# A change to a kernel

A Trainium2 kernel in Tile for eight cores. Each change is traced through the code before it is run; then its result is given, and at the end why.

## The inputs

From the reference program:

~~~python
D_MODEL = 1024
BATCH = 1
SEQ = 512
DEPTH = 1
PLE_DIM = 256
ROPE_THETA = 500000.0
EPS = 1e-6
NEG_INF = -1e30
MIX_WIDTH = D_MODEL
MLA_V_DIM = 64
MLA_NOPE_DIM = 64
MLA_ROPE_DIM = 32
MLA_QK_DIM = MLA_NOPE_DIM + MLA_ROPE_DIM
MLA_WIDTH = MIX_WIDTH // 2
MLA_HEADS = MLA_WIDTH // MLA_V_DIM
MLA_Q_RANK = 3 * D_MODEL // 8
MLA_KV_RANK = 4 * MLA_V_DIM
Q_BLOCK = 128
DIL_HEAD_DIM = 64
DIL_WIDTH = MIX_WIDTH - MLA_WIDTH
DIL_HEADS = DIL_WIDTH // DIL_HEAD_DIM
DIL_ROT_DIM = DIL_HEAD_DIM // 4
DIL_PATTERNS = ((128, 1), (512, 4), (2048, 16))
IN_SPLITS = (MLA_Q_RANK, MLA_KV_RANK, MLA_ROPE_DIM, DIL_WIDTH, DIL_WIDTH, DIL_WIDTH)
IN_WIDTH = sum(IN_SPLITS)
PEER_KEYS = 128
PEER_EXPERTS = PEER_KEYS * PEER_KEYS
PEER_HEADS = 8
PEER_QDIM = 128
PEER_HALF = PEER_QDIM // 2
PEER_TOPK = 16
PEER_CHUNK = 128
kernel_name = "hybrid_mla_dilswa_peer_encoder"
_first_inputs = setup_float32
_narrow_inputs = setup_float32
~~~

The reference program's inputs, by name, type and shape, before any split over the cores:

~~~text
x: bfloat16 [1, 512, 1024]
p: bfloat16 [1, 1, 512, 256]
g_mix: bfloat16 [1, 1024]
w_in: bfloat16 [1, 1024, 2208]
g_cq: bfloat16 [1, 384]
w_uq: bfloat16 [1, 384, 768]
g_ckv: bfloat16 [1, 256]
w_ukv: bfloat16 [1, 256, 1024]
g_out_mla: bfloat16 [1, 512]
g_out_dil: bfloat16 [1, 512]
w_out: bfloat16 [1, 1024, 1024]
g_ffn: bfloat16 [1, 1024]
w_peer_q: bfloat16 [1, 1024, 1024]
peer_keys1: bfloat16 [1, 128, 64]
peer_keys2: bfloat16 [1, 128, 64]
peer_u: bfloat16 [1, 16384, 1024]
peer_v: bfloat16 [1, 16384, 1024]
g_ple: bfloat16 [1, 1024]
w_ple_gate: bfloat16 [1, 1024, 1024]
w_ple_proj: bfloat16 [1, 256, 1024]
g_final: bfloat16 [1024]
~~~

## The kernel

This version passes the check below. Parts that the changes do not touch are left out, as marked.

~~~python
import numpy as np
import ml_dtypes
import concourse.bass as bass
from concourse import mybir
BF = mybir.dt.bfloat16
HF = mybir.dt.float16
F32 = mybir.dt.float32
I32 = mybir.dt.int32
ACT = mybir.ActivationFunctionType
ALU = mybir.AluOpType
AX = mybir.AxisListType
EPS = 1e-6
ALL = ("core_a", "core_b", "hbm")
GROUPS = [list(range(8))]
NEG = -30000.0
def input_shard_spec():
    return {
        "x": (None, ALL, None),
        "w_uq": (None, None, ALL),
        "w_ukv": (None, None, ALL),
        "w_peer_q": (None, None, ALL),
        "peer_u": (None, ALL, None),
        "peer_v": (None, ALL, None),
        "p": (None, None, ALL, None),
    }
def _mult(d):
    d = np.abs(d)
    c = (d <= 64).astype(np.float32)
    c += ((d % 4 == 0) & (d <= 256)).astype(np.float32)
    c += (d % 16 == 0).astype(np.float32)
    return c
def _rope_t(seq, rot):
    inv = 500000.0 ** (-np.arange(0, rot, 2, dtype=np.float32) / rot)
    ang = (np.arange(seq, dtype=np.float32)[:, None] * inv[None, :].astype(np.float32)).T
    c, s = np.cos(ang), np.sin(ang)
    return np.concatenate([c, c], 0), np.concatenate([-s, s], 0)
def kernel(tc, ins, outs):
    nc = tc.nc
    out = outs[0]
    bf = ml_dtypes.bfloat16
    pidx = np.arange(128)
    def pack(parts):
        cols, offs, o = [], {}, 0
        for nm, a in parts:
            a = np.ascontiguousarray(a).view(np.uint16).reshape(128, -1)
            cols.append(a)
            offs[nm] = (o, o + a.shape[1])
            o += a.shape[1]
        return np.concatenate(cols, 1).view(bf), offs, o
    pm = np.zeros((128, 96), np.float16)
    pd = np.zeros((128, 128), np.float16)
    for j in range(32):
        pm[64 + (j + 16) % 32, 64 + j] = 1
    for b0 in (0, 64):
        for j in range(16):
            pd[b0 + (j + 8) % 16, b0 + j] = 1
    ca, offa, na = pack([("identh", np.eye(128, dtype=np.float16)), ("ident", np.eye(128, dtype=bf)), ("pd", pd), ("pm", pm)])
    ca_d = nc.inline_tensor(ca, name="c_a")
    dd = np.arange(7)
    tb = _mult(128 * (dd[None, :, None] - 3) + pidx[None, None, :] - pidx[:, None, None])
    cm, sm = _rope_t(512, 32)
    cd, sd = _rope_t(512, 16)
    qs = 96.0 ** -0.5
    rm_d = nc.inline_tensor(np.concatenate([cm * qs, sm * qs], 1).astype(np.float16), name="c_rm")
    rd = np.concatenate([cd, sd], 1)
    rd_d = nc.inline_tensor(np.stack([rd * 0.125, rd]).astype(np.float16), name="c_rd")
    tb = tb.reshape(128, 896)
    nb = 896
    cn_d = nc.inline_tensor(np.where(tb == 0, NEG, np.log(np.maximum(tb, 1.0))).astype(np.float16), name="c_n")
    blocks = [(0, 1, 16), (1, 1, 8), (2, 2, 5), (4, 4, 3), (8, 8, 1)]
    code = np.concatenate(
        [((a + np.arange(n1))[:, None] * 16 + np.arange(n2)[None, :]).ravel() for a, n1, n2 in blocks])
    NCAND = code.size
    sel = (pidx[:, None] % 16 == np.arange(16)[None, :]).astype(bf)
    cc_, offc, ncol = pack([("code", np.tile(code.astype(np.int32), (128, 1))),
                            ("sel", sel)])
    cc_d = nc.inline_tensor(cc_, name="c_c")
    ropeo = np.stack([np.concatenate([cm[:, 64 * c:64 * c + 64], sm[:, 64 * c:64 * c + 64]], 1) for c in range(8)])
    ropeo_d = nc.inline_tensor(ropeo.astype(np.float32), name="c_ro")
    x, w_in, out_t = ins["x"], ins["w_in"], out
    order = {mybir.EngineType.PE, mybir.EngineType.Activation, mybir.EngineType.DVE}
    with (tc.sbuf_pool(name="cst", bufs=1) as cp, tc.psum_pool(name="psum", bufs=1) as pp,
          tc.manual_schedule(engines=order)):
        nc.scalar.preload_act_table_set("natural_log_exp_and_others")
        SYNC = mybir.DependencyInfo(mybir.DependencyClass.Sync, mybir.DependencyReason.SCHED_ONLY)
        def ps(shape, dt, tag, name):
            return pp.tile(shape, dt, tag=tag, bufs={"mm": 4, "tr": 2, "u": 2}[tag], name=name)
        uT = cp.tile([128, 16, 8, 128], BF, name="uT", tag="uT")
        vsb = cp.tile([128, 16, 1024], BF, name="vsb")
        wq = cp.tile([128, 8, 128], BF, name="wq")
        wpl = cp.tile([128, 8, 1024], BF, name="wpl")
        cat = cp.tile([128, na], BF, name="cat")
        cct = cp.tile([128, ncol], BF, name="cct")
        gmix = cp.tile([128, 8], F32, name="gmix")
        gcol = cp.tile([128, 37], F32, name="gcol")
        hT = cp.tile([128, 8, 64], F32, name="hT")
        xnT = cp.tile([128, 8, 64], HF, name="xnT")
        pproj = cp.tile([128, 8, 64], F32, name="pproj")
        halves = cp.tile([128, 128], BF, name="halves")
        ones = cp.tile([128, 128], BF, name="ones")
        iotaM = cp.tile([128, 128, 16], BF, name="iotaM")
        iotai = cp.tile([128, 128], I32, name="iotai")
        iotar = cp.tile([128, 16, 16], BF, name="iotar")
        epst = cp.tile([128, 4], F32, name="epst")
        one = cp.tile([128, 1], F32, name="one")
        nc.vector.memset(one[:], 1.0)
        EPSC = {1024: 0, 384: 1, 256: 2, 512: 3}
        for n, c in EPSC.items():
            nc.vector.memset(epst[:, c:c + 1], n * EPS)
        def a_(nm, dt=BF):
            o0, o1 = offa[nm]
            return cat[:, o0:o1].bitcast(dt) if dt != BF else cat[:, o0:o1]
        def c_(nm, dt=BF):
            o0, o1 = offc[nm]
            return cct[:, o0:o1].bitcast(dt) if dt != BF else cct[:, o0:o1]
        def stat_r(dst, parts, n, ssp, nm):
            for i, (lh, a) in enumerate(parts):
                nc.tensor.matmul(ssp, lhsT=lh, rhs=a, start=(i == 0), stop=(i == len(parts) - 1))
            nc.scalar.activation(dst, ssp, ACT.Ln, bias=epst[:, EPSC[n]:EPSC[n] + 1])
            nc.scalar.activation(dst, dst, ACT.Exp, scale=-0.5)
        def bc(ap, k):
            return ap.unsqueeze(1).broadcast_to([128, k, ap.shape[-1]])
        def gb(cols, t):
            return cols.unsqueeze(2).broadcast_to([128, cols.shape[-1], t])
        with tc.sbuf_pool(name="front", bufs=1) as fp:
            xo = fp.tile([64, 1024], BF, name="xo")
            nc.sync.dma_start(out=xo[:], in_=x[0, :, :])
            growa = fp.tile([8, 128], BF, name="growa")
            nc.scalar.dma_start(out=growa[:], in_=ins["g_mix"][0, :].rearrange("(k p) -> k p", p=128))
            growc = fp.tile([5, 128], BF, name="growc")
            nc.sync.dma_start(out=cat[:], in_=ca_d[:, :])
            wc = fp.tile([128, 8, 672], BF, name="wc")
            wcl = [nc.sync.dma_start(
                out=wc[:, 2 * q:2 * q + 2, :],
                in_=w_in[0, 256 * q:256 * q + 256, 0:672].rearrange("(k p) c -> p k c", p=128)) for q in range(4)]
            pid = nc.scalar.partition_id()
            wd = fp.tile([128, 8, 192], BF, name="wd")
            def load_d(s):
                return nc.scalar.dma_start(
                    out=wd[:, :, 64 * s:64 * s + 64],
                    in_=w_in[0, :, bass.ds(pid * 64 + (672 + 512 * s), 64)].rearrange("(k p) c -> p k c", p=128))
            load_d(0)
            load_d(1)
            ropeo_t = fp.tile([96, 128], F32, name="ropeo_t")
            nc.scalar.dma_start(out=ropeo_t[64:96, :], in_=ropeo_d[bass.ds(pid, 1), :, :].rearrange("a p c -> (a p) c"))
            for o0, o1, nm in ((0, 3, "g_cq"), (3, 5, "g_ckv")):
                nc.scalar.dma_start(out=growc[o0:o1, :], in_=ins[nm][0, :].rearrange("(k p) -> k p", p=128))
            grow = fp.tile([32, 128], BF, name="grow")
            G_FFN, G_PLE, G_FIN, G_CQ, G_CKV, G_OUT = 0, 8, 16, 24, 27, 29
            bg = []
            def bload(o, i):
                d = nc.sync.dma_start(out=o, in_=i)
                if len(bg) >= 4:
                    tc.add_manual_dep(d.ins, bg[-4].ins.name, SYNC, reason="few loads in flight")
                bg.append(d)
            def gload(o, nm, p):
                nc.sync.dma_start(out=o, in_=(ins[nm][0, :] if nm != "g_final" else ins[nm][:]).rearrange(
                    "(k p) -> k p", p=p))
            dcs = fp.tile([128, 2, 512], HF, name="dcs")
            rms = fp.tile([96, 2, 512], HF, name="rms")
            nc.gpsimd.memset(dcs[0:64, 0, :], 0.125)
            nc.gpsimd.memset(dcs[64:128, 0, :], 1.0)
            nc.gpsimd.memset(dcs[:, 1, :], 0.0)
            wcl.append(nc.sync.dma_start(out=dcs[0:16, :, :].rearrange("p a c -> p (a c)"), in_=rd_d[0, :, :]))
            wcl.append(nc.sync.dma_start(out=dcs[64:80, :, :].rearrange("p a c -> p (a c)"), in_=rd_d[1, :, :]))
            tbneg = fp.tile([128, nb], HF, name="tbneg")
            bload(tbneg[:], cn_d[:, :])
            wcl.append(bg[-1])
            wuq = fp.tile([128, 3, 96], BF, name="wuq")
            bload(wuq[:], ins["w_uq"][0, :, :].rearrange("(k p) c -> p k c", p=128))
            wcl.append(bg[-1])
            wur = fp.tile([128, 3, 96], BF, name="wur")
            nc.vector.memset(wur[:, :, 0:64], 0.0)
            wukv = fp.tile([128, 2, 128], BF, name="wukv")
            bload(wukv[:], ins["w_ukv"][0, :, :].rearrange("(k p) c -> p k c", p=128))
            wcl.append(bg[-1])
            wcl.append(nc.sync.dma_start(out=rms[64:96, :, :].rearrange("p a c -> p (a c)"), in_=rm_d[:, :]))
            gload(grow[24:32, 0:64], "g_out_mla", 64)
            gload(grow[24:32, 64:128], "g_out_dil", 64)
            gload(grow[0:8, :], "g_ffn", 128)
            gload(grow[8:16, :], "g_ple", 128)
            gload(grow[16:24, :], "g_final", 128)
            wout = fp.tile([128, 8, 1024], BF, name="wout")
            pu, pv = ins["peer_u"], ins["peer_v"]
            def load_u(e):
                bload(vsb[:, e, :], pu[0, 128 * e:128 * e + 128, :])
            load_u(0)
            load_u(1)
            load_u(2)
            after_c = len(bg)
            for e in range(3, 7):
                load_u(e)
            for hf in range(2):
                for r4 in range(2):
                    b0 = 512 * hf + 256 * r4
                    bload(wout[64 * hf:64 * hf + 64, 4 * r4:4 * r4 + 4, :],
                          ins["w_out"][0, b0:b0 + 256, :].rearrange("(r p) f -> p r f", p=64))
            for e in range(7, 10):
                load_u(e)
            after_o = len(bg)
            for e in range(10, 16):
                load_u(e)
            kk = cp.tile([128, 128], BF, name="kk")
            bload(kk[:, 0:64], ins["peer_keys1"][0, :, :])
# ... lines 205 to 208 left out
            identf = cp.tile([128, 128], F32, name="identf")
# ... lines 210 to 213 left out
            dum = cp.tile([128, 512], BF, name="dum")
            nc.gpsimd.memset(dum[:], 0.0)
            def warm(n, tag="u"):
                w = ps([128, 512], F32, tag, f"warm{len(warmed)}")
                warmed.append(w)
                for _ in range(n):
                    nc.tensor.matmul(w[:], lhsT=ones[:], rhs=dum[:], start=True, stop=True)
            warmed = []
            csend = fp.tile([128, 6, 64], HF, name="csend")
            nc.vector.memset(csend[:, 5, :], 0.0)
            vd = fp.tile([128, 4, 128], HF, name="vd")
            nc.vector.memset(vd[:, :, 0:64], 1.0)
            vm = fp.tile([128, 4, 128], HF, name="vm")
# ... lines 227 to 233 left out
            sq = fp.tile([128, 8, 64], BF, tag="sq", bufs=2, name="sq0")
            xraw = fp.tile([128, 8, 64], BF, name="xraw")
            nc.vector.tensor_copy(xraw[:], tp[:])
            nc.vector.tensor_tensor(sq[:], xraw[:], xraw[:], ALU.mult)
            xg = fp.tile([128, 8, 64], F32, tag="xg", bufs=2, name="xg0")
            nc.vector.tensor_tensor(xg[:], xraw[:], gb(gmix[:], 64), ALU.mult)
            r0 = fp.tile([128, 64], F32, name="r0")
            ssp = ps([128, 64], F32, "u", "ss0")
            stat_r(r0[:], [(ones[:], sq[:, k, :]) for k in range(8)], 1024, ssp[:], "0")
            xoT = fp.tile([128, 8, 64], HF, name="xoT")
            X0 = cp.tile([128, 8, 8, 64], HF, name="X0", tag="XT")
            for n in range(2):
                ks = slice(4 * n, 4 * n + 4)
                xodone = nc.vector.tensor_tensor(xoT[:, ks, :], xg[:, ks, :], bc(r0[:], 4), ALU.mult)
                with tc.collective(replica_groups=GROUPS, shared_outs=[X0[:, ks, :, :]], sems=1, stream="xo"[n]) as cc:
                    inc = cc.remote_dma_broadcast_einops(
                        X0[:, ks, :, :], xoT[:, ks, :], remote_sem=cc.sems[0], repeat="R p k f -> S p k R f")
                    cc.wait_inc(cc.sems[0], inc, acquire=[X0[:, ks, :, :]])
            for d in wcl[3:] + bg[3:after_c]:
                tc.add_manual_dep(d.ins, xodone.ins.name, SYNC, reason="behind the broadcast of x")
            NOSYNC = mybir.DependencyInfo(mybir.DependencyClass.NoSync, mybir.DependencyReason.SCHED_ONLY)
            for d in wcl[4:] + bg[3:after_c]:
                tc.add_manual_dep(d.ins, wcl[3].ins.name, NOSYNC, reason="behind the last of wc")
            for d in bg[3:after_c]:
                tc.add_manual_dep(d.ins, wcl[5].ins.name, NOSYNC, reason="behind the tables")
# ... lines 259 to 264 left out
            osend = fp.tile([128, 512], HF, name="osend")
            class Head:
                pass
            def head(masked, nm):
                hd = Head()
                hd.masked, hd.nm = masked, nm
                hd.PT = fp.tile([128, 4, 4, 128], HF, name="PT" + nm)
                hd.P, hd.d, hd.O = {}, {}, {}
                return hd
            def score(hd, i):
                S = ps([128, 512], F32, "mm", f"S{hd.nm}{i}")
                nc.tensor.matmul(S[:], lhsT=hd.q[:, 128 * i:128 * i + 128], rhs=hd.k[:, :], start=True,
                                 stop=not hd.masked)
                if hd.masked:
                    nc.tensor.matmul(S[:], lhsT=identh, rhs=tbneg[:, 128 * (3 - i):128 * (3 - i) + 512],
                                     start=False, stop=True)
                exps(hd, i, S)
            def exps(hd, i, S):
                m = fp.tile([128, 1], F32, tag="m", name=f"m{hd.nm}{i}", bufs=4)
                nc.vector.tensor_reduce(m[:], S[:], AX.X, ALU.max, negate=True)
                P = fp.tile([128, 512], HF, tag="P", name=f"P{hd.nm}{i}", bufs=4)
                if hd.masked:
                    nc.scalar.activation(P[:], S[:], ACT.Exp, bias=m[:])
                else:
                    d = fp.tile([128, 1], F32, tag="d", name=f"d{hd.nm}{i}", bufs=4)
                    nc.scalar.activation(P[:], S[:], ACT.Exp, bias=m[:], accum_out=d[:])
                    hd.d[i] = d
                hd.P[i] = P
            def scale(hd, i):
                d, P = hd.d[i], hd.P[i]
                nc.vector.reciprocal(d[:], d[:])
                nc.vector.tensor_scalar(P[:], P[:], d[:], None, ALU.mult)
            def turn(hd, i):
                pt = ps([128, 4, 128], HF, "tr", f"pt{hd.nm}{i}")
                for kt in range(4):
                    nc.tensor.transpose(pt[:, 3 - kt, :], hd.P[i][:, 128 * kt:128 * kt + 128], identh)
                if i in ((1, 3) if hd.masked else (2,)):
                    nc.scalar.copy(hd.PT[:, :, i, :], pt[:])
                else:
                    nc.vector.tensor_copy(hd.PT[:, :, i, :], pt[:])
            def gather(hd, i):
                if i % 2 == 0:
                    hd.O[i // 2] = ps([128, 2, 128], F32, "u" if hd.masked else "mm", f"O{hd.nm}{i}")
                for kt in range(4):
                    nc.tensor.matmul(hd.O[i // 2][:, i % 2, :], lhsT=hd.v[:, kt, :], rhs=hd.PT[:, 3 - kt, i, :],
                                     start=(kt == 0), stop=(kt == 3))
            def denom(hd, osl, dsl):
                hd.rec = fp.tile([128, 2, 256], F32, name="rec" + hd.nm, tag="r" + hd.nm)
                for n in range(2):
                    nc.scalar.activation(hd.rec[osl, n, :].rearrange("p (a b) -> p a b", a=2), hd.O[n][dsl, :, :], ACT.Ln)
                nc.scalar.activation(hd.rec[osl, :, :], hd.rec[osl, :, :], ACT.Exp, scale=-1.0)
            def settle(hd, osl):
                for n in range(2):
                    nc.vector.tensor_tensor(
                        osend[osl, 256 * n:256 * n + 256].rearrange("p (a b) -> p a b", a=2), hd.O[n][osl, :, :],
                        hd.rec[osl, n, :].rearrange("p (a b) -> p a b", a=2), ALU.mult)
            tpus = {}
            def turn_u(e, act=False, tag=None):
                tpu = ps([128, 8, 128], BF, "u" if tag is None else tag, f"tpu{e}")
                for k in range(8):
                    nc.tensor.transpose(tpu[:, k, :], vsb[:, e, 128 * k:128 * k + 128], ident)
                if act is None:
                    tpus[e] = tpu
                else:
                    evac_u(e, tpu, act)
            def evac_u(e, tpu, act):
                if act:
                    nc.scalar.copy(uT[:, e, :, :], tpu[:])
                else:
                    nc.vector.tensor_scalar(uT[:, e, :, :].bitcast(I32), tpu[:].bitcast(I32), 0, None, ALU.bitwise_or)
            D, M = head(True, "d"), head(False, "m")
# ... lines 336 to 341 left out
            nc.tensor.transpose(gps2[:], grow[:], ident[0:32, 0:32])
            for o0, o1, p0, n in ((0, 24, 0, 1024), (29, 37, 24, 512)):
                nc.vector.tensor_scalar(gcol[:, o0:o1], gps2[:, p0:p0 + o1 - o0], float(n) ** 0.5, None, ALU.mult)
            qks = fp.tile([128, 512], HF, name="qks")
            nc.scalar.copy(qks[:], qkp[:])
            load_d(2)
            vps = ps([128, 4, 64], F32, "mm", "vdps")
            def vproj(i):
                for k in range(8):
                    nc.tensor.matmul(vps[:, i, :], lhsT=X0[:, k, 2 * i:2 * i + 2, :].rearrange("p a b -> p (a b)"),
                                     rhs=wd[:, k, 128:192], start=(k == 0), stop=(k == 7))
            gpc = ps([128, 37], BF, "u", "gpsc")
            nc.tensor.transpose(gpc[:, 0:5], growc[:], ident[0:5, 0:5])
            for o0, o1, n in ((24, 27, 384), (27, 29, 256)):
                nc.vector.tensor_scalar(gcol[:, o0:o1], gpc[:, o0 - 24:o1 - 24], float(n) ** 0.5, None, ALU.mult)
            qkr = ps([128, 512], F32, "mm", "qkr")
            nc.tensor.matmul(qkr[:], lhsT=a_("pd", HF), rhs=qks[:], start=True, stop=True)
            ra = fp.tile([128, 512], HF, tag="ra", name="ra_d")
            rb = fp.tile([128, 512], HF, tag="rb", name="rb_d")
            nc.vector.tensor_tensor(ra[:], qks[:], dcs[:, 0, :], ALU.mult)
            nc.vector.tensor_tensor(rb[:], qkr[:], dcs[:, 1, :], ALU.mult)
            D.q = fp.tile([64, 512], HF, name="qdT")
            D.k = fp.tile([64, 512], HF, name="kdT")
# ... lines 365 to 377 left out
            def hd_mm(w, o):
                for k in range(3):
                    nc.tensor.matmul(o[:], lhsT=w[:, k, :], rhs=C[:, k, :, :].rearrange("p a b -> p (a b)"),
                                     start=(k == 0), stop=(k == 2))
            def mla_q():
# ... lines 383 to 385 left out
                M.q = fp.tile([96, 512], HF, name="qmT")
                M.k = fp.tile([96, 512], HF, name="kmT")
                ram = fp.tile([128, 512], HF, name="ra_m", tag="rm")
                rbm = fp.tile([128, 512], HF, name="rb_m", tag="rmb")
# ... lines 390 to 394 left out
                nc.vector.tensor_tensor(rbm[64:96, :], qmr[64:96, :], rms[64:96, 1, :], ALU.mult)
                return ram, rbm
            def mla_k(ram, rbm):
                kps = ps([64, 512], F32, "mm", "kps")
                for k in range(2):
                    nc.tensor.matmul(kps[:], lhsT=wukv[:, k, 0:64],
                                     rhs=C[:, 3 + k, :, :].rearrange("p a b -> p (a b)"), start=(k == 0), stop=(k == 1))
                nc.vector.tensor_tensor(M.q[64:96, :], ram[64:96, :], rbm[64:96, :], ALU.add)
                nc.scalar.copy(M.k[0:64, :], kps[:])
                nc.vector.tensor_copy(M.k[64:96, :].rearrange("p (a b) -> p a b", a=8), C[64:96, 5, :, :])
            def mla_v():
                vpm = ps([128, 4, 64], F32, "tr", "vmps")
                for i in range(4):
                    for k in range(2):
                        nc.tensor.matmul(vpm[:, i, :],
                                         lhsT=C[:, 3 + k, 2 * i:2 * i + 2, :].rearrange("p a b -> p (a b)"),
                                         rhs=wukv[:, k, 64:128], start=(k == 0), stop=(k == 1))
                nc.scalar.copy(vm[:, :, 0:64], vpm[:])
            sqc = fp.tile([128, 5, 64], BF, name="sqc")
            nc.scalar.activation(sqc[:], ct[:, 0:5, :], ACT.Square)
            krs = fp.tile([96, 64], HF, name="krs")
            nc.scalar.copy(krs[64:96, :], ct[64:96, 5, :])
            lo, hi = slice(0, 64), slice(64, 128)
            cg = fp.tile([128, 8, 64], F32, tag="xg", bufs=2, name="cg")
            nc.vector.tensor_tensor(cg[:, 0:5, :], ct[:, 0:5, :], gb(gcol[:, G_CQ:G_CQ + 5], 64), ALU.mult)
            rc = fp.tile([128, 2, 64], F32, name="rc")
# ... lines 421 to 430 left out
            kra = fp.tile([96, 128], F32, name="kra")
            nc.vector.tensor_tensor(kra[64:96, 0:64], krs[64:96, :], ropeo_t[64:96, 0:64], ALU.mult)
            nc.vector.tensor_tensor(kra[64:96, 64:128], krp[64:96, :], ropeo_t[64:96, 64:128], ALU.mult)
            C = fp.tile([128, 6, 8, 64], HF, name="C")
            def send_c(ks, st):
                with tc.collective(replica_groups=GROUPS, shared_outs=[C[:, ks, :, :]], sems=1, stream=st) as cc:
                    inc = cc.remote_dma_broadcast_einops(
                        C[:, ks, :, :], csend[:, ks, :], remote_sem=cc.sems[0], repeat="R p k f -> S p k R f")
                    cc.wait_inc(cc.sems[0], inc, acquire=[C[:, ks, :, :]])
            nc.vector.tensor_tensor(csend[:, 0:3, :], cg[:, 0:3, :], bc(rc[:, 0, :], 3), ALU.mult)
            send_c(slice(0, 3), "c")
# ... lines 442 to 444 left out
            for d in bg[after_c:after_o]:
                tc.add_manual_dep(d.ins, csdone.ins.name, SYNC, reason="behind the broadcast of c")
# ... lines 447 to 484 left out
            for d in bg[after_o:bg_o]:
                tc.add_manual_dep(d.ins, osdone.ins.name, SYNC, reason="behind the exchange of o")
            orecv = fp.tile([128, 8, 64], HF, name="orecv")
            with tc.collective(replica_groups=GROUPS, shared_outs=[orecv[:]], sems=1, stream="o") as cc:
                inc = cc.remote_dma_broadcast_einops(
                    orecv[:], osend[:].rearrange("p (s f) -> p s f", s=8), remote_sem=cc.sems[0],
                    rearrange="R p S f -> S p R f")
                cc.wait_inc(cc.sems[0], inc, acquire=[orecv[:]])
            nc.gpsimd.tensor_copy(identf[:], ident)
            turn_u(3, False, "tr")
            turn_u(4, True, "tr")
            sqo = fp.tile([128, 8, 64], BF, tag="sq", bufs=2, name="sqo")
            nc.vector.tensor_tensor(sqo[:], orecv[:], orecv[:], ALU.mult)
            og = fp.tile([128, 8, 64], F32, tag="xg", bufs=2, name="og")
            nc.vector.tensor_tensor(og[:], orecv[:], gb(gcol[:, G_OUT:G_OUT + 8], 64), ALU.mult)
            ro = fp.tile([128, 64], F32, name="ro")
            sso = ps([128, 64], F32, "tr", "sso")
            stat_r(ro[:], [(halves[:], sqo[:, k, :]) for k in range(8)], 512, sso[:], "o")
            mx = fp.tile([128, 8, 64], HF, name="mx")
# ... lines 504 to 509 left out
            sqh = fp.tile([128, 8, 64], BF, tag="sq", bufs=2, name="sqh")
            hg = fp.tile([128, 8, 64], F32, tag="xg", bufs=2, name="hg")
# ... lines 512 to 524 left out
            rh = fp.tile([128, 64], F32, name="rh")
            turn_u(8)
            stat_r(rh[:], [(ones[:], sqh[:, k, :]) for k in range(8)], 1024, ssh[:], "h")
            XT = cp.tile([128, 8, 8, 64], HF, name="XT", tag="XT")
            with tc.collective(replica_groups=GROUPS, shared_outs=[XT[:]], sems=2, stream="x") as cc:
                incs = []
                for n in range(2):
                    ks = slice(4 * n, 4 * n + 4)
                    nc.vector.tensor_tensor(xnT[:, ks, :], hg[:, ks, :], bc(rh[:], 4), ALU.mult)
                    incs.append(cc.remote_dma_broadcast_einops(
                        XT[:, :, ks, :], xnT[:, ks, :], remote_sem=cc.sems[n], repeat="R p k f -> S p R k f"))
                for n in range(2):
                    cc.wait_inc(cc.sems[n], incs[n], acquire=[XT[:, :, 4 * n:4 * n + 4, :]])
        with tc.sbuf_pool(name="peer", bufs=1, reuse_waits="tile") as qp:
            A = qp.tile([128, 16, 4, 8, 16], BF, name="A", tag="A")
            aps = {}
            def first(e, ks=range(8)):
                if ks[0] == 0:
                    aps[e] = ps([128, 512], F32, "mm", f"ap{e}")
                ap = aps[e]
                for k in ks:
                    nc.tensor.matmul(ap[:], lhsT=uT[:, e, k, :], rhs=XT[:, :, k, :], start=(k == 0), stop=(k == 7))
                if ks[-1] < 7:
                    return
                nc.scalar.activation(A[:, e, :, :, :].rearrange("p j r t -> p r j t"),
                                     ap[:].rearrange("p (r j t) -> p r j t", r=8, j=4), ACT.Gelu)
            Grs, oh = {}, {}
            pix = qp.tile([128, 3, 64], BF, name="pix")
            Grt = [qp.tile([128, 8, 16, 16], BF, name=f"Gr{j}") for j in range(4)]
            yrt = {j: qp.tile([128, 1024], BF, name=f"yr{j}", tag="yr", bufs=2) for j in range(2)}
            def open_buffers():
                nc.vector.memset(pix[:, 0, 0:1], 0.0)
                for j in range(4):
                    nc.vector.memset(Grt[j][:, 0, 0, 0:1], 0.0)
                for j in range(2):
                    nc.vector.memset(yrt[j][:, 0:1], 0.0)
            def onehot(j):
                o1 = qp.tile([128, 128, 16], BF, tag="o1", name=f"o1_{j}", bufs=2)
                o2 = qp.tile([128, 128, 16], BF, tag="o2", name=f"o2_{j}", bufs=2)
                def pb(s):
                    return pix[:, s, 16 * j:16 * j + 16].unsqueeze(1).broadcast_to([128, 128, 16])
                nc.vector.tensor_tensor(o2[:], iotaM[:], pb(1), ALU.is_equal)
                nc.vector.tensor_tensor(o1[:], iotaM[:], pb(0), ALU.is_equal)
                nc.vector.tensor_tensor(o1[:], o1[:], pb(2), ALU.mult)
                oh[j] = (o1, o2)
            def gates(j):
                o1, o2 = oh[j]
                Gs = qp.tile([128, 128, 16], BF, tag="Gs", name=f"Gs{j}", bufs=2)
                for t4 in range(4):
                    gp = ps([128, 4, 128], F32, ("tr", "u")[t4 % 2], f"gp{j}{t4}")
                    for t in range(4):
                        nc.tensor.matmul(gp[:, t, :], lhsT=o2[:, :, 4 * t4 + t], rhs=o1[:, :, 4 * t4 + t],
                                         start=True, stop=True)
                    nc.scalar.copy(Gs[:, :, 4 * t4:4 * t4 + 4].rearrange("p i t -> p t i"), gp[:])
                Gr = Grt[j]
                with tc.collective(replica_groups=GROUPS, shared_outs=[Gr[:]], sems=1, stream=f"g{j % 2}") as cc:
                    inc = cc.remote_dma_broadcast_einops(
                        Gr[:].rearrange("p r i t -> p r (i t)"), Gs[:].rearrange("p (s i) t -> p s (i t)", s=8),
                        remote_sem=cc.sems[0], rearrange="R p S f -> S p R f")
                    cc.wait_inc(cc.sems[0], inc, acquire=[Gr[:]])
                Grs[j] = Gr
            def weigh(j):
                for e2 in range(2):
                    es = slice(8 * e2, 8 * e2 + 8)
                    nc.vector.tensor_tensor(A[:, es, j, :, :], A[:, es, j, :, :],
                                            Grs[j][:, :, es, :].rearrange("p r e t -> p e r t"), ALU.mult)
# ... lines 591 to 593 left out
            def second(j, n, es=range(16)):
                if n == 0:
                    ybs[j] = qp.tile([128, 1024], BF, tag="yb", name=f"yb{j}", bufs=2)
                yb = ybs[j]
                if es[0] == 0:
                    yps[j, n] = ps([128, 512], F32, "mm", f"yp{j}{n}")
                yp = yps[j, n]
                for e in es:
                    nc.tensor.matmul(yp[:], lhsT=A[:, e, j, :, :].rearrange("p r t -> p (r t)"),
                                     rhs=vsb[:, e, 512 * n:512 * n + 512], start=(e == 0), stop=(e == 15))
                if es[-1] < 15:
                    return
                nc.scalar.copy(yb[:, 512 * n:512 * n + 512], yp[:])
                if n == 0 and j < 3:
                    return
                if n == 0 or j < 3:
                    yrs[j] = yrt[j] if j < 2 else qp.tile([128, 1024], BF, name=f"yr{j}", tag="yr", bufs=2)
                cs = slice(0, 1024) if j < 3 else slice(512 * n, 512 * n + 512)
                yr = yrs[j][:, cs]
                st = f"y{j % 2}" if j < 3 or n == 0 else "y0"
                with tc.collective(replica_groups=GROUPS, shared_outs=[yr], sems=1, stream=st) as cc:
                    inc = cc.remote_dma_broadcast_einops(
                        yr, yb[:, cs], remote_sem=cc.sems[0], rearrange="R (S a) f -> S (R a) f")
                    cc.wait_inc(cc.sems[0], inc, acquire=[yr])
            sqy = qp.tile([128, 8, 64], BF, name="sqy")
            hgy = qp.tile([128, 8, 64], BF, name="hgy")
            ry = qp.tile([128, 64], F32, name="ry")
            def collect(j, c0=0, c1=8):
                js, cs = slice(16 * j, 16 * j + 16), slice(c0, c1)
                yr = yrs[j]
                yt = ps([128, c1 - c0, 16], F32, "u", f"yt{j}{c0}")
                for c in range(c0, c1):
                    nc.tensor.matmul(yt[:, c - c0, :], lhsT=yr[:, 128 * c:128 * c + 128], rhs=c_("sel"),
                                     start=True, stop=True)
                nc.vector.tensor_tensor(hT[:, cs, js], yt[:], hT[:, cs, js], ALU.add)
                nc.vector.tensor_tensor(hgy[:, cs, js], hT[:, cs, js], gb(gcol[:, G_PLE + c0:G_PLE + c1], 16), ALU.mult)
                nc.vector.tensor_tensor(sqy[:, cs, js], hT[:, cs, js], hT[:, cs, js], ALU.mult)
            def finish_(j):
                js = slice(16 * j, 16 * j + 16)
                ssy = ps([128, 16], F32, "u", f"ssy{j}")
                stat_r(ry[:, js], [(ones[:], sqy[:, k, js]) for k in range(8)], 1024, ssy[:], f"y{j}")
# ... lines 635 to 638 left out
            kblk = qp.tile([128, 256], BF, name="kblk")
# ... lines 640 to 645 left out
            for ks in (range(4), range(4, 8)):
                for k in ks:
                    q_last = nc.tensor.matmul(qps[:], lhsT=wq[:, k, :], rhs=XT[:, :, k, :], start=(k == 0), stop=(k == 7))
                if ks[0] == 0:
                    q_first = q_last
                    first(0, ks)
                    nc.scalar.preload_act_table_set("gelu_and_others")
                    first_late = len(bg)
                    po = cp.tile([64, 256], BF, name="po")
                    bload(po[:], ins["p"][0, 0, :, :])
                    wpr = cp.tile([128, 2, 1024], BF, name="wpr")
                    bload(wpr[:], ins["w_ple_proj"][0, :, :].rearrange("(k p) c -> p k c", p=128))
                    bload(cct[:], cc_d[:, :])
                    for e in range(0, 16, 2):
                        bload(vsb[:, e:e + 2, :], pv[0, 128 * e:128 * e + 256, :].rearrange("(e p) d -> p e d", p=128))
                    for q in range(4):
                        bload(wpl[:, 2 * q:2 * q + 2, :],
                              ins["w_ple_gate"][0, 256 * q:256 * q + 256, :].rearrange("(k p) c -> p k c", p=128))
                    for d in bg[first_late:]:
                        tc.add_manual_dep(d.ins, q_first.ins.name, SYNC, reason="behind the broadcast of h")
            qsb = qp.tile([128, 512], HF, name="qsb")
            nc.vector.tensor_copy(qsb[:], qps[:])
            first(0, range(4, 8))
            senc = qp.tile([128, 4, 256], F32, name="senc")
            for b2 in range(2):
                sps = ps([128, 2, 256], F32, "tr", f"sps{b2}")
                for bb in range(2):
                    b = 2 * b2 + bb
                    nc.tensor.matmul(sps[:, bb, :], lhsT=qsb[:, 128 * b:128 * b + 128], rhs=kblk[:],
                                     start=True, stop=True)
                nc.vector.scalar_tensor_tensor(
                    senc[:, 2 * b2:2 * b2 + 2, :].bitcast(I32).rearrange("p b (s k) -> p (b s) k", s=2),
                    sps[:].bitcast(I32).rearrange("p b (s k) -> p (b s) k", s=2), -128,
                    iotai[:].unsqueeze(1).broadcast_to([128, 4, 128]), ALU.bitwise_and, ALU.bitwise_or)
            for e in range(1, 7):
                first(e)
            vv = qp.tile([128, 4, 2, 16], F32, name="vv")
            for b in range(4):
                for s in range(2):
                    src = senc[:, b, 128 * s:128 * s + 128]
                    t2 = qp.tile([128, 128], F32, tag="t2", name=f"t2_{b}{s}", bufs=2)
                    nc.vector.max(out=vv[:, b, s, 0:8], in_=src)
                    nc.vector.match_replace(out=t2[:], in_to_replace=vv[:, b, s, 0:8], in_values=src, imm_value=-3e38)
                    nc.vector.max(out=vv[:, b, s, 8:16], in_=t2[:])
            idi = qp.tile([128, 2, 4, 16], I32, name="idi")
            idb = qp.tile([128, 2, 4, 16], BF, name="idb")
            for s in range(2):
                nc.vector.tensor_scalar(idi[:, s, :, :], vv[:, :, s, :].bitcast(I32), 127, None, ALU.bitwise_and)
            nc.vector.tensor_copy(idb[:], idi[:])
            idr = qp.tile([128, 8, 16, 16], BF, name="idr", tag="Gs", bufs=2)
            nc.scalar.copy(idr[:].rearrange("p a r k -> p (a r) k"),
                           idb[:].rearrange("p s b r -> p (s b r)").unsqueeze(2).broadcast_to([128, 128, 16]))
            cand = qp.tile([128, 4, NCAND], F32, name="cand")
            o = 0
            for a, n1, n2 in blocks:
                nc.vector.tensor_tensor(
                    cand[:, :, o:o + n1 * n2].rearrange("p b (r c) -> p b r c", r=n1),
                    vv[:, :, 0, a:a + n1].unsqueeze(3).broadcast_to([128, 4, n1, n2]),
                    vv[:, :, 1, 0:n2].unsqueeze(2).broadcast_to([128, 4, n1, n2]), ALU.add)
                o += n1 * n2
            nc.vector.scalar_tensor_tensor(
                cand[:].bitcast(I32), cand[:].bitcast(I32), -256,
                c_("code", I32).unsqueeze(1).broadcast_to([128, 4, NCAND]), ALU.bitwise_and, ALU.bitwise_or)
            tops = qp.tile([128, 4, 16], F32, name="tops")
            for b in range(4):
                t3 = qp.tile([128, NCAND], F32, tag="t3", name=f"t3_{b}", bufs=2)
                nc.vector.max(out=tops[:, b, 0:8], in_=cand[:, b, :])
                nc.vector.match_replace(out=t3[:], in_to_replace=tops[:, b, 0:8], in_values=cand[:, b, :], imm_value=-3e38)
                nc.vector.max(out=tops[:, b, 8:16], in_=t3[:])
            ge = qp.tile([128, 4, 16], F32, name="ge")
            nc.vector.tensor_tensor(ge[:], tops[:], tops[:, :, 0:1].broadcast_to([128, 4, 16]), ALU.subtract)
            rki = qp.tile([128, 2, 64], I32, name="rki")
            rkb = qp.tile([128, 2, 64], BF, name="rkb")
            topf = tops[:].bitcast(I32).rearrange("p b k -> p (b k)")
            nc.vector.tensor_scalar(rki[:, 0, :], topf, 4, 15, ALU.arith_shift_right, ALU.bitwise_and)
            nc.vector.tensor_scalar(rki[:, 1, :], topf, 15, None, ALU.bitwise_and)
            nc.vector.tensor_copy(rkb[:], rki[:])
            eq = qp.tile([128, 8, 16, 16], BF, name="eq", tag="Gs", bufs=2)
            nc.vector.tensor_tensor(
                eq[:], rkb[:].rearrange("p s (b k) -> p (s b) k", b=4).unsqueeze(2).broadcast_to([128, 8, 16, 16]),
                iotar[:].unsqueeze(1).broadcast_to([128, 8, 16, 16]), ALU.is_equal)
            nc.vector.tensor_tensor(eq[:], eq[:], idr[:], ALU.mult)
            val = qp.tile([128, 3, 64], BF, name="val")
            for w in (8, 4, 2):
                nc.vector.tensor_tensor(eq[:, :, 0:w, :], eq[:, :, 0:w, :], eq[:, :, w:2 * w, :], ALU.add)
            nc.vector.tensor_tensor(val[:, 0:2, :].rearrange("p s (b k) -> p (s b) k", b=4), eq[:, :, 0, :],
                                    eq[:, :, 1, :], ALU.add)
            nc.scalar.activation(ge[:], ge[:], ACT.Exp)
            gs = qp.tile([128, 4], F32, name="gs")
            nc.vector.tensor_reduce(gs[:], ge[:], AX.X, ALU.add)
            nc.vector.reciprocal(gs[:], gs[:])
            nc.vector.tensor_tensor(val[:, 2, :].rearrange("p (b k) -> p b k", b=4), ge[:],
                                    gs[:].unsqueeze(2).broadcast_to([128, 4, 16]), ALU.mult)
            first(7)
            first(8)
            first(9)
            vt = [ps([16, 2 - q, 512], BF, ("tr", "u")[q], f"vt{q}") for q in range(2)]
            for b in range(4):
                for q in range(3):
                    nc.tensor.transpose(vt[q // 2][:, q % 2, 128 * b:128 * b + 128], val[:, q, 16 * b:16 * b + 16], ident)
            vsend = qp.tile([16, 8, 3, 64], BF, name="vsend")
            for q in range(2):
                nc.vector.tensor_copy(vsend[:, :, 2 * q:2 * q + 2 - q, :].rearrange("p r s t -> p s r t"),
                                      vt[q][:].rearrange("p s (r t) -> p s r t", r=8))
            with tc.collective(replica_groups=GROUPS, shared_outs=[pix[:]], sems=1, stream="o") as cc:
                inc = cc.remote_dma_broadcast_einops(
                    pix[:].rearrange("p s t -> p (s t)"), vsend[:].rearrange("p r s t -> p r (s t)"),
                    remote_sem=cc.sems[0], rearrange="R k S f -> S (R k) f")
                cc.wait_inc(cc.sems[0], inc, acquire=[pix[:]])
            first(10)
            tp = ps([128, 2, 64], BF, "tr", "tp_p")
            for k in range(2):
                nc.tensor.transpose(tp[:, k, :], po[:, 128 * k:128 * k + 128], ident[0:64, 0:64])
            pT = cp.tile([128, 2, 64], BF, name="pT")
            nc.vector.tensor_copy(pT[:], tp[:])
            first(11)
            pj = ps([128, 8, 64], F32, "tr", "pj")
            for c in range(8):
                for k in range(2):
                    nc.tensor.matmul(pj[:, c, :], lhsT=wpr[:, k, 128 * c:128 * c + 128], rhs=pT[:, k, :],
                                     start=(k == 0), stop=(k == 1))
            nc.scalar.copy(pproj[:], pj[:])
            onehot(0)
            first(12)
            onehot(1)
            first(13)
            gates(0)
            onehot(2)
            first(14)
            first(15)
            gates(1)
            weigh(0)
            onehot(3)
            gates(2)
            second(0, 0)
            weigh(1)
            gates(3)
            nc.scalar.preload_act_table_set("natural_log_exp_and_others")
            second(0, 1)
            weigh(2)
            second(1, 0)
            collect(0)
            second(1, 1)
            finish_(0)
            weigh(3)
            second(2, 0)
            collect(1)
            second(2, 1)
            finish_(1)
            second(3, 0)
            T0, T1 = slice(0, 48), slice(48, 64)
            gt = qp.tile([128, 8, 64], F32, name="gt", tag="senc")
            ga = qp.tile([128, 8, 64], F32, name="ga")
            sqf = qp.tile([128, 8, 64], BF, name="sqf")
            hgf = qp.tile([128, 8, 64], F32, name="hgf", tag="hgy2")
            def gate_mm(gp, cs, ts, ks=range(8)):
                for c in cs:
                    for k in ks:
                        nc.tensor.matmul(gp[:, c - cs[0], :], lhsT=wpl[:, k, 128 * c:128 * c + 128], rhs=hgy[:, k, ts],
                                         start=(k == 0 and (len(ks) == 8 or c == cs[0])),
                                         stop=(k == 7 and (len(ks) == 8 or c == cs[-1])))
            def cut(cs):
                return slice(cs[0], cs[-1] + 1)
            def gate_z(gp, cs, ts):
                ch = cut(cs)
                nc.vector.tensor_tensor(gt[:, ch, ts], gp[:], bc(ry[:, ts], len(cs)), ALU.mult)
                nc.vector.scalar_tensor_tensor(ga[:, ch, ts], gt[:, ch, ts], -1.0, gt[:, ch, ts], ALU.mult, ALU.min)
                nc.scalar.activation(ga[:, ch, ts], ga[:, ch, ts], ACT.Exp)
                nc.scalar.activation(ga[:, ch, ts], ga[:, ch, ts], ACT.Ln, bias=one[:])
            def gate_s(cs, ts):
                ch = cut(cs)
                nc.vector.scalar_tensor_tensor(gt[:, ch, ts], gt[:, ch, ts], 0.0, ga[:, ch, ts], ALU.min, ALU.subtract)
                nc.scalar.activation(gt[:, ch, ts], gt[:, ch, ts], ACT.Exp)
            def gate_h(cs, ts):
                ch = cut(cs)
                nt = ts.stop - ts.start
                nc.vector.tensor_tensor(gt[:, ch, ts], gt[:, ch, ts], pproj[:, ch, ts], ALU.mult)
                nc.vector.tensor_tensor(hT[:, ch, ts], hT[:, ch, ts], gt[:, ch, ts], ALU.add)
                nc.scalar.activation(sqf[:, ch, ts], hT[:, ch, ts], ACT.Square)
                (nc.gpsimd if nt > 16 else nc.vector).tensor_tensor(hgf[:, ch, ts], hT[:, ch, ts], gb(gcol[:, G_FIN + cs[0]:G_FIN + cs[-1] + 1], nt),
                                        ALU.mult)
            def stat_f(ts, nm):
                nt = ts.stop - ts.start
                ssf = ps([nt, 1], F32, "u", "ssf" + nm)
                for c in range(8):
                    nc.tensor.matmul(ssf[:], lhsT=sqf[:, c, ts], rhs=ones[:, 0:1], start=(c == 0), stop=(c == 7))
                rf = qp.tile([nt, 1], F32, name="rf" + nm)
                nc.scalar.activation(rf[:], ssf[:], ACT.Ln, bias=epst[0:nt, 0:1])
                nc.scalar.activation(rf[:], rf[:], ACT.Exp, scale=-0.5)
                return rf
            def turn_f(ts, nm, cs=range(8), tpo=None):
                nt = ts.stop - ts.start
                tpo = tpo or [ps([nt, 512], F32, "mm" if nt == 48 else "tr", f"tpo{nm}{n}") for n in range(2)]
                for c in cs:
                    nc.tensor.transpose(tpo[c // 4][:, 128 * (c % 4):128 * (c % 4) + 128], hgf[:, c, ts], identf[:])
                return tpo
            def send_f(tpo, rf, ts, nm, st):
                nt = ts.stop - ts.start
                of = qp.tile([nt, 1024], BF, name="of" + nm)
                if nt < 48:
                    ofs = cp.tile([128, 16, 1024], BF, name="ofs" + nm, tag="uT")[0:nt, 0:8, :]
                else:
                    ofs = qp.tile([nt, 8, 1024], BF, name="ofs" + nm, tag="A")[:]
                nc.vector.tensor_scalar(of[:, 0:512], tpo[0][:], rf[:], None, ALU.mult)
                nc.scalar.activation(of[:, 512:1024], tpo[1][:], ACT.Copy, scale=rf[:])
                with tc.collective(replica_groups=GROUPS, shared_outs=[ofs], sems=1, stream=st) as cc:
                    inc = cc.remote_dma_broadcast_einops(
                        ofs, of[:], remote_sem=cc.sems[0], repeat="R p f -> S p R f")
                    cc.wait_inc(cc.sems[0], inc, acquire=[ofs])
                return out_t[0, :, :].rearrange("(r p) f -> p r f", p=64)[ts, :, :], ofs
            lo4, hi4 = range(4), range(4, 8)
            collect(2)
            second(3, 1, range(6))
            finish_(2)
            g0 = ps([128, 4, 48], F32, "mm", "gate0")
            gate_mm(g0, lo4, T0)
            gate_z(g0, lo4, T0)
            g1 = ps([128, 4, 48], F32, "mm", "gate1")
            gate_mm(g1, hi4, T0)
            gate_z(g1, hi4, T0)
            gate_s(lo4, T0)
            gate_s(hi4, T0)
            second(3, 1, range(6, 16))
            gate_h(lo4, T0)
            collect(3, 0, 4)
            gate_h(hi4, T0)
            g2 = ps([128, 8, 16], F32, "mm", "gate2")
            gate_mm(g2, range(8), T1, lo4)
            tpo0 = turn_f(T0, "0", lo4)
            collect(3, 4, 8)
            rf0 = stat_f(T0, "0")
            turn_f(T0, "0", hi4, tpo0)
            o0, i0 = send_f(tpo0, rf0, T0, "0", "x")
            finish_(3)
            nc.scalar.preload_act_table_set("gelu_and_others")
            gate_mm(g2, range(8), T1, hi4)
            warm(5, "u")
            nc.sync.dma_start(out=o0, in_=i0)
            nc.vector.tensor_tensor(gt[:, :, T1], g2[:], bc(ry[:, T1], 8), ALU.mult)
            nc.scalar.activation(gt[:, :, T1], gt[:, :, T1], ACT.Tanh, scale=0.5)
            nc.scalar.preload_act_table_set("natural_log_exp_and_others")
            nc.vector.scalar_tensor_tensor(gt[:, :, T1], gt[:, :, T1], 1.0, pproj[:, :, T1], ALU.add, ALU.mult)
            nc.vector.scalar_tensor_tensor(hT[:, :, T1], gt[:, :, T1], 0.5, hT[:, :, T1], ALU.mult, ALU.add)
            nc.vector.tensor_tensor(sqf[:, :, T1], hT[:, :, T1], hT[:, :, T1], ALU.mult)
            nc.vector.tensor_tensor(hgf[:, :, T1], hT[:, :, T1], gb(gcol[:, G_FIN:G_FIN + 8], 16), ALU.mult)
            rf1 = stat_f(T1, "1")
            tpo1 = turn_f(T1, "1")
            o1, i1 = send_f(tpo1, rf1, T1, "1", "y1")
            nc.scalar.dma_start(out=o1, in_=i1)
~~~

## The check

Each version is built for the chip and then run in the instruction-level simulator with its race detector on. The run must end, and the outputs must be finite and agree with the reference within bounds. A version can fail by a data race, a semaphore race, a deadlock, NaN or inf, wrong values, a read of memory that it has not written, or a refusal by the build. The simulator fills memory that was never written with NaN and refuses most reads of bytes that still belong to an earlier tile. Tile gives a tile its slot at its first write; tiles of one tag take their slots in the order in which the code first writes them, while other ready work may be reordered; a deadlock over slots is found when the kernel is built. The race detector takes semaphore waits and drains, with what follows from them, as order. Queue order serves between TensorE's matmuls and transposes, except in the row-tile case below; on another engine it does not order a compute instruction's write after an earlier compute instruction's read, whatever the distance. It also counts as data races, when nothing orders them, two engines on one PSUM bank and 32-partition quadrant, reads included; two matmuls from different row tiles of one tiling mode into one bank and quadrant; and two Pool instructions in which different Q7 cores both read or both write the same 16 partitions, the cores being counted from each operand's start partition. A wait on an engine's compute instruction covers its earlier compute instructions. Most reads of SBUF or PSUM bytes last written under another tensor's name are refused, padding included.

## Change 1, to the kernel above

~~~diff
--- before.py
+++ after.py
@@ -1,6 +1,7 @@
 import numpy as np
 import ml_dtypes
 import concourse.bass as bass
+from concourse.libnrt import PhysicalAddress, get_dma_mask_from_physical, logical_to_physical_core_id
 from concourse import mybir
 BF = mybir.dt.bfloat16
 HF = mybir.dt.float16
@@ -849,9 +850,15 @@
                 nc.vector.tensor_scalar(of[:, 0:512], tpo[0][:], rf[:], None, ALU.mult)
                 nc.scalar.activation(of[:, 512:1024], tpo[1][:], ACT.Copy, scale=rf[:])
                 with tc.collective(replica_groups=GROUPS, shared_outs=[ofs], sems=1, stream=st) as cc:
-                    inc = cc.remote_dma_broadcast_einops(
-                        ofs, of[:], remote_sem=cc.sems[0], repeat="R p f -> S p R f")
-                    cc.wait_inc(cc.sems[0], inc, acquire=[ofs])
+                    for arm in tc.SwitchCoreId([mybir.EngineType.Pool]):
+                        rank = arm.logical % 8
+                        chip = [logical_to_physical_core_id(arm.logical - rank + r, arm.node_id_4) for r in range(8)]
+                        to = PhysicalAddress.from_phys(chip[0], node_id=arm.node_id_4)
+                        cc.remote_dma(ofs[:, rank, :], of[:], remote_sem=cc.sems[0], pid=to.pnc, routing_id=to.rid,
+                                      dma_engine_mask=get_dma_mask_from_physical(arm.pa.phys, chip[0]))
+                        if rank == 0:
+                            inc = sum(get_dma_mask_from_physical(c, chip[0]).bit_count() for c in chip)
+                            cc.wait_inc(cc.sems[0], inc, acquire=[ofs])
                 return out_t[0, :, :].rearrange("(r p) f -> p r f", p=64)[ts, :, :], ofs
             lo4, hi4 = range(4), range(4, 8)
             collect(2)
~~~

### Trace

1. The diff in order.
 - Hunk 1 adds an import of `PhysicalAddress`, `get_dma_mask_from_physical` and `logical_to_physical_core_id`. It touches no buffer.
 - Hunk 2 is inside `send_f`. It removes one `remote_dma_broadcast_einops` from `of` into `ofs` and the unconditional `cc.wait_inc(..., acquire=[ofs])`. In their place is a `tc.SwitchCoreId` on Pool, one arm per core. Each arm sends `of[:]` to `ofs[:, rank, :]` on core `chip[0]`, and only the arm with `rank == 0` waits. Buffers: `of0`, `of1`, `ofs0` (tag `A`), `ofs1` (tag `uT`). Semaphore: `cc.sems[0]` of streams `x` and `y1`. No PSUM bank or pool size changes.

2. Import. The names are used only inside `send_f`: `chip` by `logical_to_physical_core_id`, `to` by `PhysicalAddress.from_phys`, and the masks. `bass` and `mybir` are still imported. Nothing in device memory follows from this line.

3. Shapes of the new send. For T0, `ts = slice(0, 48)`, so `nt = 48`. `of` is [48, 1024] and `ofs` is [48, 8, 1024], so `ofs[:, 0, :]`, `ofs[:, 3, :]` and `ofs[:, 7, :]` are each [48, 1024] and match `of[:]`. For T1, `nt = 16`. `ofs` is the view `[0:16, 0:8, :]` of a [128, 16, 1024] tile, so `ofs[:, 7, :]` is [16, 1024] and is inside it. Both sides are BF16 in SBUF, and the partition dimension stays dim 0. Shapes and bounds close.

4. Slot sizes. `ofs0` has 8 * 1024 = 8192 elements per partition, and `A` has 16 * 4 * 8 * 16 = 8192. `ofs1` has 16384 elements, and `uT` has 16 * 8 * 128 = 16384. Neither slot grows, and those declarations are unchanged.

5. Who writes `ofs`? In the removed code, `repeat="R p f -> S p R f"` put sender R's rows at index R on every destination S. Each core therefore received eight blocks. In the new code, `to = PhysicalAddress.from_phys(chip[0], ...)` does not depend on `rank`.
 - Arm 0: core 0 sends to core 0, block 0.
 - Arm 3: core 3 sends to core 0, block 3.
 - Arm 7: core 7 sends to core 0, block 7.
 
 So core 0 gets blocks 0 to 7, and cores 1 to 7 get no block at all. No arm writes the sender's own `ofs` except on core 0.

6. Is the count on core 0 right? The wait is for `sum(get_dma_mask_from_physical(c, chip[0]).bit_count() for c in chip)`, and each sender's `dma_engine_mask` is `get_dma_mask_from_physical(arm.pa.phys, chip[0])`. With `arm.logical - rank + r` running over r = 0..7, `chip` lists the senders' own cores, so the eight masks summed are the eight masks sent. The Trainium skill's DMA page says a DMA's semaphore counts the engines that finish, each engine's increment landing after its data. One increment per engine in the mask would agree with this sum. How the builder scales a remote increment is not shown, so this closes only as consistent.

7. Can core 0 be overwritten while `A` is still read? The last readers of `A` are the matmuls of `second(3, 1, range(6, 16))`, which come before the first `send_f` in the code. The collective still names `shared_outs=[ofs]`, as before, so the receiver's slot stays part of its handshake. `uT` is last read in `first(15)`, long before `ofs1`. Nothing on core 0's side turns into a fault on these lines.

8. Source side. `of` is written by `nc.vector.tensor_scalar(of[:, 0:512], ...)` and by `nc.scalar.activation(of[:, 512:1024], ...)`, which together cover all 1024 columns before the send. Each call has its own name, `of0` or `of1`, and neither is rewritten. The send inside the arm reads `of[:]` as a traced access. Closed.

9. Who reads `ofs`, and on which cores? `send_f` returns `ofs` outside the switch, and the callers run:
 - `nc.sync.dma_start(out=o0, in_=i0)`
 - `nc.scalar.dma_start(out=o1, in_=i1)`
 
 Neither is inside an arm or any condition, so all eight cores execute both. `i0` covers [48, 8, 1024], all eight blocks, and `i1` covers [16, 8, 1024].

10. Run by hand on three cores.
 - Core 0: the arm sends block 0 and waits for all eight senders. The store then reads blocks 0 to 7, all written under `ofs0`.
 - Core 3: the arm sends to core 0 with no wait, because `if rank == 0` is false. The store then reads partitions 0 to 47 of `ofs0`, and nothing on core 3 has written one byte under that name.
 - Core 7: the same as core 3.

11. What do those bytes hold on core 3? The slot has the tag `A`. It was filled by `nc.scalar.activation(A[:, e, :, :, :]...)` for e = 0..15 and multiplied in place by `weigh(0)` to `weigh(3)`. The whole 8192 elements per partition were last written under the name `A`. The store therefore reads bytes of an earlier tile, which the check refuses. The second store meets the same case: tag `uT`, filled by the `evac_u` writes under `uT`, then read as `ofs1`.

12. Could another path give cores 1 to 7 the data? The removed broadcast was the only writer of `ofs`, and the printed lines hold no memset, copy or local send into it. If the refusal were absent, the same store would put gate-weighted activations into `out` on seven cores, which is a wrong value and comes after the read. That only core 0's output may be compared would not help, since the refusal is at the read.

13. Deadlock or a semaphore race? Cores 1 to 7 wait on nothing new, and core 0 waits for sends that no other core withholds. Streams `x` and `y1` each carry one such exchange, with their own `cc.sems[0]`. No cycle appears in the printed lines.

14. Weighing. The send itself is well formed, and core 0's path looks complete. The certain fault is the unconditional store on cores 1 to 7 of a tile that nobody writes there, in a slot whose bytes belong to `A` (then `uT`). It does not depend on the schedule. What stays open is the builder's treatment of a wait in one arm only and of `acquire` there. The forecast is a refused read of another tile's data at the first output store.

Verdict before the run: it reads memory that it has not written, or goes out of bounds (chance of passing: 18 in 100).

### Result

The version read memory that it had not written, or went out of bounds.

~~~text
concourse.bass_interp.WorkerFailure: Worker process crashed during simulation: 3 (exit code 1), 4 (exit code 1), 5 (exit code 1), 6 (exit code 1), 7 (exit code 1), 8 (exit code 1)
Worker 3 raised RuntimeError: Attempt to read data for sbuf tensor ofs0_1792 (id: 164) accessed memory that's potentially conflicting with
- A_822 (line 540, id: 98)
(The other workers' errors are in this exception's `raised`, and on stderr.)
~~~

## Trying a fix

Step 11 found it: `ofs0_1792` is the 48-row tile, and `A_822` the earlier owner of its slot. Worker 3 is one receiver-less core running the unconditional `o0` store. The `o1` store over `uT` repeats the slip. Both stores belong in the rank 0 arm.

~~~diff
--- before.py
+++ after.py
@@ -888,5 +888,7 @@
             gate_mm(g2, range(8), T1, hi4)
             warm(5, "u")
-            nc.sync.dma_start(out=o0, in_=i0)
+            for arm in tc.SwitchCoreId([mybir.EngineType.SP]):
+                if arm.logical % 8 == 0:
+                    nc.sync.dma_start(out=o0, in_=i0)
             nc.vector.tensor_tensor(gt[:, :, T1], g2[:], bc(ry[:, T1], 8), ALU.mult)
             nc.scalar.activation(gt[:, :, T1], gt[:, :, T1], ACT.Tanh, scale=0.5)
@@ -899,3 +901,5 @@
             tpo1 = turn_f(T1, "1")
             o1, i1 = send_f(tpo1, rf1, T1, "1", "y1")
-            nc.scalar.dma_start(out=o1, in_=i1)
+            for arm in tc.SwitchCoreId([mybir.EngineType.SP]):
+                if arm.logical % 8 == 0:
+                    nc.sync.dma_start(out=o1, in_=i1)
~~~

Only rank 0 now reads `ofs0` and `ofs1`, after the counts acquired for them, so no core reads a tile it never received. Both stores issue from SP, which keeps the switch off the manually ordered engines. No space is added. The main risk is that seven cores leave `out` unwritten, which fails if every core's output is compared; a second is the build's handling of SP arms. Chance of passing: 66 in 100.

The patched version passed the check.

The run confirms that confining both stores to rank 0 is enough, and that the check does not need `out` written on the other seven cores, the risk the forecast named. The patch cures the fault and keeps the gather on core 0. It gives up issuing the second store from Activation; both now share the SP queue. The two hunks ran together, so neither is proven alone, and the patched version was not run on a chip.

## Why change 1 failed

The deciding rule is the check's: most reads of SBUF or PSUM bytes last written under another tensor's name are refused, and the store's read is one of them. In this kernel `cc.wait_inc` declares a count, and the join pads the other arms up to the largest, so the store after the join ran on unfed cores too. Before the change, the `repeat="R p f -> S p R f"` push filled all eight blocks on every core.

On a chip (not run), the seven cores would store old `A` data to `out`. The printed code does not show whether anything uses their `out`, so harm is unclear.

The trace in hindsight. The forecast was right, and steps 9 to 11 decided it.

Step 13 is false in "Cores 1 to 7 wait on nothing new": their store follows the join and waits for the largest count over the arms, which the join makes up. There is still no hang. Step 1 ("only the arm with `rank == 0` waits") and step 10 (core 0's arm "waits for all eight senders") are false in the same way: the arm only declares the count, and the store after the join is what waits, on every core.

Step 14 left open "the builder's treatment of a wait in one arm only"; that padding rule settles it. Step 6 left the increment scaling open. The refusal does not bear on it, but the patched version ran to its end with that count.

The second fault, `ofs1` over `uT`, does not appear in the printed message. The patched version lacks it, because that store too is under a rank 0 condition. Only step 11's fill of `uT` rests partly on left-out lines, since just some of the `turn_u` calls are printed.

To carry over. When a broadcast into every core is replaced by sends to one core, check that each reader of the received tile is confined to that core, or that the other cores that read it get its bytes written another way, because a wait declared in one arm does not keep a read after the join from running on cores that received nothing.
